# A change to a kernel

A Trainium2 kernel in Tile for eight cores. Each change is traced through the code before it is run; then its result is given, and at the end why.

## The inputs

From the reference program:

~~~python
D_MODEL = 1024
BATCH = 1
SEQ = 512
DEPTH = 2
D_BRANCH = 512
D_MIX = 3 * D_BRANCH
A_HEADS = 4
A_QK_DIM = 64
A_V_DIM = 2 * A_QK_DIM
A_QK_COLS = A_HEADS * 2 * A_QK_DIM
A_V_COLS = A_HEADS * A_V_DIM
B_HEADS = 4
B_QK_DIM = 64
B_V_DIM = 128
B_QK_COLS = B_HEADS * B_QK_DIM
B_V_COLS = B_HEADS * B_V_DIM
RET_CHUNK = 128
ROPE_BASE = 10000.0
C_GROUPS = 4
C_GROUP_DIM = D_BRANCH // C_GROUPS
POOL_WINDOWS = (2, 4, 8, 16)
NUM_BUCKETS = 32
MAX_DISTANCE = 128
Q_BLOCK = 128
EPS = 1e-6
COLUMN_SIZES = (A_QK_COLS, A_QK_COLS, A_V_COLS, D_BRANCH,
                B_QK_COLS, B_QK_COLS, B_V_COLS, D_BRANCH,
                D_BRANCH, D_BRANCH)
D_IN = 2 * A_QK_COLS + A_V_COLS + 2 * B_QK_COLS + B_V_COLS + 4 * D_BRANCH
kernel_name = "hybrid_diffattn_retention_pool_encoder"
_drawn_inputs = setup_float32
def setup_float32(seed: int = 0) -> dict:
    key = jax.random.key(0)
    ks = jax.random.split(key, 11)
    x = jax.random.normal(ks[0], (BATCH, SEQ, D_MODEL), jnp.float32)
    norm_w = 1.0 + 0.05 * jax.random.normal(ks[1], (DEPTH, D_MODEL), jnp.float32)
    w_in = jax.random.normal(ks[2], (DEPTH, D_MODEL, D_IN), jnp.float32) * D_MODEL ** -0.5
    diff_lambda = 0.1 * jax.random.normal(ks[3], (DEPTH, 4, A_QK_DIM), jnp.float32)
    diff_subln_w = 1.0 + 0.05 * jax.random.normal(ks[4], (DEPTH, A_V_DIM), jnp.float32)
    e = jnp.stack([5.0 + jnp.arange(B_HEADS, dtype=jnp.float32),
                   5.5 + jnp.arange(B_HEADS, dtype=jnp.float32)])
    ret_decay_logit = (jnp.log(jnp.power(2.0, e) - 1.0)[None]
                       + 0.05 * jax.random.normal(ks[5], (DEPTH, 2, B_HEADS), jnp.float32))
    pool_w = jax.random.normal(ks[6], (DEPTH, C_GROUPS, C_GROUP_DIM, C_GROUP_DIM), jnp.float32) * C_GROUP_DIM ** -0.5
    pool_scale = 0.5 + 0.1 * jax.random.normal(ks[7], (DEPTH, D_BRANCH), jnp.float32)
    w_out = jax.random.normal(ks[8], (DEPTH, D_MIX, D_MODEL), jnp.float32) * D_MIX ** -0.5
    rel_bias = 0.1 * jax.random.normal(ks[9], (NUM_BUCKETS, A_HEADS), jnp.float32)
    final_norm_w = 1.0 + 0.05 * jax.random.normal(ks[10], (D_MODEL,), jnp.float32)
    return {'x': x, 'norm_w': norm_w, 'w_in': w_in, 'diff_lambda': diff_lambda,
            'diff_subln_w': diff_subln_w, 'ret_decay_logit': ret_decay_logit,
            'pool_w': pool_w, 'pool_scale': pool_scale, 'w_out': w_out,
            'rel_bias': rel_bias, 'final_norm_w': final_norm_w}
def setup_float32(seed=0):
    import zlib
    import numpy as np
    out = dict(_drawn_inputs(seed))
    spreads = {}
    factors = {'diff_lambda': 4.214, 'diff_subln_w': 3.336}
    for name, (base, spread) in spreads.items():
        noise = np.random.default_rng([zlib.crc32(name.encode()), seed]).standard_normal(out[name].shape)
        drawn = base * np.exp(spread * noise) if base else spread * noise
        out[name] = __import__('jax').numpy.asarray(drawn.astype(out[name].dtype))
    for name, factor in factors.items():
        out[name] = (out[name] * factor).astype(out[name].dtype)
    return out
def setup_inputs():
    return {k: jnp.asarray(v).astype(jnp.bfloat16) for k, v in setup_float32(0).items()}
~~~

## The kernel

This version passes the check below. Parts that the changes do not touch are left out, as marked.

~~~python
import math
import ml_dtypes
import numpy as np
from concourse import bass, mybir
from concourse.libnrt import (
    PhysicalAddress,
    get_dma_mask_from_physical,
    logical_to_physical_core_id,
)
from concourse.kernels.custom_comms.operand import DstId, remote_transfer
A = mybir.ActivationFunctionType
OP = mybir.AluOpType
AX = mybir.AxisListType
BF = mybir.dt.bfloat16
F32 = mybir.dt.float32
I16 = mybir.dt.int16
EPS = 1e-6
OFF = dict(aq=0, ak=512, av=1024, ag=1536, bq=2048, bk=2304, bv=2560, bg=3072, cu=3584, cg=4096)
def input_shard_spec():
    heads = ("core_b", "hbm")
    return {
        "x": (None, "core_a", None),
        "rel_bias": (None, heads),
        "pool_w": (None, heads, None, None),
        "pool_scale": (None, heads),
        "ret_decay_logit": (None, None, heads),
    }
def _bucket(d):
    half, exact = 16, 8
    n = np.abs(d)
    nf = np.maximum(n, 1).astype(np.float32)
    large = exact + (np.log(nf / np.float32(exact)) / np.float32(math.log(128 / exact))
                     * np.float32(half - exact)).astype(np.int32)
    large = np.minimum(large, half - 1)
    return np.where(d > 0, half, 0) + np.where(n < exact, n, large)
def _constants():
    bf = ml_dtypes.bfloat16
    eye = np.eye(128, dtype=np.float32)
    pair = (np.arange(128)[:, None] % 64 == np.arange(128)[None, :] % 64) * 0.125
    cc = np.concatenate([eye, eye[::-1], pair], 1)
    cb = np.zeros((8, 128, 1024), np.float32)
    for c in range(8):
        j, h = c % 4, c // 4
        w = (2, 4, 8, 16)[j]
        s = np.arange(256) + 256 * h
        lo = np.clip(s - w // 2, 0, 512)
        hi = np.clip(s + (w - w // 2), 0, 512)
        inv = 1.0 / (hi - lo)
        for b in range(4):
            base = 256 * h + 128 * b if b < 2 else 256 * (1 - h) + 128 * (b - 2)
            sp = np.arange(128)[:, None] + base
            cb[c, :, b * 256:(b + 1) * 256] = ((sp >= lo) & (sp < hi)) * inv - (sp == s)
    cf = np.zeros((2, 128, 259), np.float32)
    theta = 1.0 / (10000.0 ** np.linspace(0.0, 1.0, 32))
    for h in range(2):
# ... lines 56 to 65 left out
def _masks(ps, pds):
    n = len(pds)
    per = min(16 // n, 8)
    taken, out = 0, [0] * n
    order = sorted(range(n), key=lambda i: bin(get_dma_mask_from_physical(ps, pds[i])).count("1"))
    for i in order:
        free = get_dma_mask_from_physical(ps, pds[i]) & ~taken
        mine = [e for e in range(16) if free >> e & 1][:per]
        assert len(mine) == per
        out[i] = sum(1 << e for e in mine)
        taken |= out[i]
    return out
def _exchange(tc, cc, sem, sends, done):
    for arm in tc.SwitchCoreId([mybir.EngineType.Pool], n=512):
        r = arm.logical % 8
        todo = sends(r)
        pds = [logical_to_physical_core_id(arm.logical - r + d, arm.node_id_4, trn_type="TRN2") for d, _, _ in todo]
        transfers = []
        for pd, mask, (_, src, dst) in zip(pds, _masks(arm.pa.phys, pds), todo):
            pa = PhysicalAddress.from_phys(pd)
            transfers.append(remote_transfer(dst_ids=[DstId(rid=pa.rid, pnc=pa.pnc)], dma_engine_mask=mask,
                                             remote_sem=sem.sem, src=src, dst=dst))
        cc.remote_dma_fused(transfers, local_sem=done)
def kernel(tc, ins, outs):
    with tc.manual_schedule():
        _kernel(tc, ins, outs)
def _kernel(tc, ins, outs):
# ... lines 93 to 98 left out
    scr = nc.dram_tensor("bias_scr", [1, 1024], BF)
    with (tc.sbuf_pool(name="sbuf", bufs=1) as pool, tc.sbuf_pool(name="work", bufs=2) as work,
          tc.psum_pool(name="ps", bufs=4) as pp, tc.psum_pool(name="ps2", bufs=2) as pp2):
        def T(shape, dt, name):
            return pool.tile(shape, dt, name=name)
        def bank(name, dt=F32):
            n = 512 if dt == F32 else 1024
            return pp.tile([128, n], dt, name=name, tag="bank")
        def pair_bank(name):
            return pp2.tile([128, 2, 512], F32, name=name, tag="pair")
        pid = nc.sync.partition_id()
        j = nc.sync.snap(pid % 4)
        h = nc.sync.snap(pid // 4)
        PK = [T([128, 512], BF, f"pk{l}") for l in range(2)]
        PV = [[T([128, 384], BF, f"pv{l}{b}") for b in range(2)] for l in range(2)]
        MX0 = [T([128, 4, 256], BF, f"mx0{i}") for i in range(3)]
        MX1 = [T([128, 4, 64], BF, f"mx1{i}") for i in range(3)]
        XR1 = T([128, 8, 64], BF, "xr1t")
        XT1 = [T([128, 4, 256], BF, f"xt1{i}") for i in range(2)]
        ST = T([4, 256], F32, "st")
        OB = T([128, 8, 512], BF, "OB")
        shared = [t[:] for t in (*PK, *PV[0], *PV[1], *MX0, *MX1, *XT1, XR1, ST, OB)]
        xr = [T([128, 1024], BF, f"xr{b}") for b in range(2)]
        CC = T([128, 384], BF, "CC")
        PR = T([40, 128], BF, "PR")
# ... lines 124 to 143 left out
        nc.gpsimd.dma_start(out=PR[22:30, 0:64], in_=ins["diff_lambda"].rearrange("l a d -> (l a) d"))
        nc.gpsimd.dma_start(out=PR[32:40], in_=ins["final_norm_w"].rearrange("(k p) -> k p", p=128))
        W = [{n: T([128, 8, w], BF, f"W{n}{l}") for n, w in
              (("ak", 128), ("bk", 128), ("aq", 128), ("bq", 128), ("vu", 384), ("ag", 128), ("bg", 128), ("cg", 128))}
             for l in range(2)]
        def wload(l, name, tile=None, dst=0, width=128, ks=slice(0, 8)):
            src = ins["w_in"][l, :, bass.ds(j * width + OFF[name], width)].rearrange("(k p) f -> p k f", p=128)
            return nc.sync.dma_start(out=W[l][tile or name][:, ks, dst:dst + width], in_=src[:, ks])
        nc.sync.dma_start(out=oh_s[:], in_=oh_d[bass.ds(h, 1)].rearrange("o p f -> p (o f)"))
        wload(0, "ak")
        wload(0, "bk", width=64)
        CF = T([128, 259], F32, "CF")
        nc.sync.dma_start(out=CF[:], in_=cf_d[bass.ds(h, 1)].rearrange("o p f -> p (o f)"))
        wload(0, "aq")
        wload(0, "bq", width=64)
        ident = CC[:, 0:128]
        flip = CC[:, 128:256]
        dup = CC[:, 256:384]
        tab = CF[:, 0:256]
# ... lines 163 to 168 left out
        nc.vector.memset(OB[0:64], 0.0)
        def keep_warm(n, dst=None):
            dst = bank("wps")[:] if dst is None else dst
            for _ in range(n):
                nc.tensor.matmul(dst, warm[:, 0:128], warm[:, 0:dst.shape[1]], start=True, stop=True)
        keep_warm(7)
        gs = T([1, 1024], BF, "gs")
        gp = pair_bank("gp")
        for i in range(2):
            nc.tensor.matmul(gp[0:1, i], rb[:], oh_s[:, 512 * i:512 * i + 512], start=True, stop=True)
        da, db = T([128, 384], F32, "da"), T([128, 384], F32, "db")
# ... lines 180 to 198 left out
        TB = T([128, 2, 384], BF, "TB")
# ... lines 200 to 202 left out
        XT0 = T([128, 8, 256], BF, "xt0")
        tps = [bank("tp", BF), bank("tp", BF)]
        def transpose_x(b):
            for k in range(8):
                nc.tensor.transpose(tps[k // 4][:, 256 * (k % 4) + 128 * b:256 * (k % 4) + 128 * b + 128],
                                    xr[b][:, 128 * k:128 * k + 128], ident)
# ... lines 209 to 214 left out
                nc.vector.tensor_scalar(XT0[:, k], src, nwf[:, k:k + 1], 0.0, op0=OP.mult, op1=OP.add)
            else:
                nc.scalar.activation(XT0[:, k], src, A.Copy, scale=nwf[:, k:k + 1])
        def dupcols(l, n, eng):
            eng.tensor_copy(W[l][n][:, :, 64:96], W[l][n][:, :, 32:64])
            eng.tensor_copy(W[l][n][:, :, 96:128], W[l][n][:, :, 0:32])
        dupcols(0, "bk", nc.vector)
        nc.vector.tensor_scalar(da[:], dd[:], 0.0, 0.0, op0=OP.max, op1=OP.add)
        nc.vector.tensor_scalar(db[:], dd[:], -1.0, 0.0, op0=OP.mult, op1=OP.max)
        bulk = []
        def in_turn(dma, after=None):
            if len(bulk) >= 4:
                after = bulk[-4]
            if after is not None:
                tc.add_manual_dep(dma.ins, after.ins.name,
                                  mybir.DependencyInfo(mybir.DependencyClass.Sync, mybir.DependencyReason.DATA), reason="load order")
            bulk.append(dma)
        def gate_loads(l, after=None):
            for name in (("cu",) if l else ()) + ("bg", "cg", "ag"):
                to = W[l]["vu"][:, :, 256:384] if name == "cu" else W[l][name][:]
                src = ins["w_in"][l, :, bass.ds(j * 128 + OFF[name], 128)].rearrange("(k p) f -> p k f", p=128)
                for k in (0, 4):
                    in_turn(nc.sync.dma_start(out=to[:, k:k + 4], in_=src[:, k:k + 4]), after)
                    after = None
        gate_loads(0)
        CB = T([128, 1024], BF, "CB")
        in_turn(nc.sync.dma_start(out=CB[:], in_=cb_d[bass.ds(pid, 1)].rearrange("o p f -> p (o f)")))
        pw = T([128, 2, 128], BF, "pw")
        in_turn(nc.sync.dma_start(out=pw[:], in_=ins["pool_w"].rearrange("l o c d -> c (l o) d")))
        xc = T([128, 2, 256], BF, "xc")
        in_turn(nc.sync.dma_start(out=xc[:], in_=ins["x"][0, :, bass.ds(j * 256, 256)].rearrange("(b p) d -> p b d", p=128)))
        WO0 = T([128, 12, 256], BF, "WO0")
        for i in (2, 0, 1):
            in_turn(nc.sync.dma_start(out=WO0[:, 4 * i:4 * i + 4],
                                      in_=ins["w_out"][0, 512 * i:512 * i + 512, bass.ds(j * 256, 256)].rearrange("(k p) f -> p k f", p=128)))
        for name, tile, dst, width in (("ak", "ak", 0, 128), ("bk", "bk", 0, 64), ("aq", "aq", 0, 128), ("bq", "bq", 0, 64),
                                       ("av", "vu", 0, 128), ("bv", "vu", 128, 128)):
            src = ins["w_in"][1, :, bass.ds(j * width + OFF[name], width)].rearrange("(k p) f -> p k f", p=128)
            for k in range(0, 8, 4 if width == 128 else 8):
                e = k + (4 if width == 128 else 8)
                in_turn(nc.sync.dma_start(out=W[1][tile][:, k:e, dst:dst + width], in_=src[:, k:e]))
        DT = [T([128, 2, 384], F32, f"DT{l}") for l in range(2)]
        PT = T([128, 40], F32, "PT")
        nlam = T([128, 2], F32, "nlam")
        swl = T([128, 2], F32, "swl")
        lg = T([128, 2, 2], F32, "lg")
        lamp = T([64, 2, 2], F32, "lamp")
        lgo = T([128, 2, 2], F32, "lgo")
        def small_parameters():
            pr = bank("pr", BF)
            nc.tensor.transpose(pr[:, 0:40], PR[:, :], ident[0:40, 0:40])
            nc.vector.tensor_copy(PT[:], pr[:, 0:40])
            lv = PT[0:64, 22:30].rearrange("p (l a) -> p l a", l=2)
            nc.vector.tensor_mul(lamp[:], lv[:, :, 0::2], lv[:, :, 1::2])
        def lambdas():
            lps = bank("lps")
            nc.tensor.matmul(lps[:, 0:4], onesf[0:64, :], lamp[:].rearrange("p l a -> p (l a)"), start=True, stop=True)
            lame = T([128, 2, 2], F32, "lame")
            nc.scalar.activation(lame[:].rearrange("p l a -> p (l a)"), lps[:, 0:4], A.Exp)
            nc.gpsimd.tensor_sub(nlam[:], lame[:, :, 1], lame[:, :, 0])
            for l in range(2):
                li = 0.8 - 0.6 * math.exp(-0.3 * l)
                nc.gpsimd.tensor_scalar(nlam[:, l:l + 1], nlam[:, l:l + 1], -li, 0.0, op0=OP.add, op1=OP.add)
                nc.gpsimd.tensor_scalar(swl[:, l:l + 1], PT[:, 16 + l:17 + l], 1.0 - li, 0.0, op0=OP.mult, op1=OP.add)
        def decay_start(l):
            nc.gpsimd.tensor_scalar(DT[l][:, 0], db[:], lg[:, l, 1:2], 0.0, op0=OP.mult, op1=OP.add)
        def decay_tables(l):
            nc.vector.scalar_tensor_tensor(DT[l][:, 0], da[:], lg[:, l, 0:1], DT[l][:, 0], op0=OP.mult, op1=OP.add)
            nc.scalar.activation(DT[l][:, 0], DT[l][:, 0], A.Exp)
            nc.scalar.activation(DT[l][:, 1], dd[:], A.Exp, scale=lgo[:, l, 0:1], bias=lgo[:, l, 1:2])
# ... lines 285 to 288 left out
        def decay_parameters():
            nc.gpsimd.tensor_scalar(lg[:], dl[:], 0.0, 0.0, op0=OP.min, op1=OP.add)
            nc.gpsimd.tensor_sub(lg[:], lg[:], lgn[:])
            lsel = T([128, 2, 2], F32, "lsel")
            nc.gpsimd.tensor_mul(lsel[:], lg[:], CF[:, 257:259].unsqueeze(1).broadcast_to([128, 2, 2]))
            lown = T([128, 2], F32, "lown")
            nc.gpsimd.tensor_add(lown[:], lsel[:, :, 0], lsel[:, :, 1])
            nc.gpsimd.tensor_scalar(lgo[:, :, 0], lown[:], CF[:, 256:257], 0.0, op0=OP.mult, op1=OP.add)
            nc.gpsimd.tensor_scalar(lgo[:, :, 1], lown[:], 256.0, 0.0, op0=OP.mult, op1=OP.add)
        with tc.collective(replica_groups=[list(range(8))], shared_outs=shared, sems=20) as cc:
            S = list(cc.sems)
            def layer(l, xt, order, stats, send_mixed, hooks, also_send):
                Wl = W[l]
                EK = T([128, 512], BF, f"ek{l}")
                EV = [T([128, 384], BF, f"ev{l}{b}") for b in range(2)]
                def projT(dst, w, between=None):
                    for n, k in enumerate(order):
                        if n == 4 and between is not None:
                            between()
                        nc.tensor.matmul(dst, Wl[w][:, k], xt(k), start=n == 0, stop=n == 7)
                ka, kb = bank("ka"), bank("kb")
                scales = []
                projT(ka[:, 0:256], "ak", lambda: scales.extend(stats()))
                rb_, rc_, tabr = scales
                projT(kb[:, 0:256], "bk")
                def scaled(dst, src, c=1.0):
                    if rb_ is None:
                        nc.vector.tensor_scalar(dst, src, c, 0.0, op0=OP.mult, op1=OP.add)
                    else:
                        nc.vector.scalar_tensor_tensor(dst, src, c, rb_[:], op0=OP.mult, op1=OP.mult)
                scaled(EK[:, 0:256], ka[:, 0:256])
                hooks[3]()
                nc.vector.tensor_mul(EK[:, 256:512], kb[:, 0:256], tabr)
                _exchange(tc, cc, S[2 * l], lambda r: [(r ^ 4, EK[:], PK[l][:])], S[14])
                cc.wait_inc(S[2 * l], 8, acquire=[PK[l][:]])
                qp, qbp = bank("qp"), bank("qbp")
                projT(qp[:, 0:256], "aq")
                projT(qbp[:, 0:256], "bq")
                qa = T([128, 256], BF, "qa")
                scaled(qa[:], qp[:, 0:256], 0.125)
                qb0 = T([128, 256], BF, "qb0")
                nc.vector.tensor_mul(qb0[:], qbp[:, 0:256], tabr)
                hooks[0]()
                def vu_half(b):
                    pv = bank("pvp")
                    for n, k in enumerate(order):
                        nc.tensor.matmul(pv[:, 0:384], xt(k)[:, 128 * b:128 * b + 128], Wl["vu"][:, k], start=n == 0, stop=n == 7)
                    if rc_ is None:
                        nc.scalar.copy(EV[b][:], pv[:, 0:384])
                    else:
                        nc.scalar.activation(EV[b][:], pv[:, 0:384], A.Copy, scale=rc_[:, b:b + 1])
                def send_values(b):
                    sem = S[2 * l + 1] if b else S[17 + l]
                    _exchange(tc, cc, sem, lambda r: [(r ^ 4, EV[b][:], PV[l][b][:])], S[14])
                    cc.wait_inc(sem, 8, acquire=[PV[l][b][:]])
                KX, VX = (EK, PK[l]), (EV, PV[l])
                sds = [T([128, 2, 256], BF, f"sd{a}") for a in range(2)]
                sps = []
                def retention_scores(a):
                    sps.append(bank("sp"))
                    for s, b in enumerate((1, 0)):
                        nc.tensor.matmul(sps[a][:, 256 * s:256 * s + 256], KX[a][:, 256 + 128 * b:384 + 128 * b], qb[:], start=True, stop=True)
                def retention_decay(a):
                    d0 = DT[l][:, a, 0:256]
                    decay = bass.AP(tensor=d0.tensor, offset=d0.offset, ap=[list(d0.ap[0]), [128, 2], [1, 256]])
                    nc.vector.tensor_mul(sds[a][:], sps[a][:].rearrange("p (s q) -> p s q", s=2), decay)
                mx = T([128, 2, 2, 2], F32, "mx")
                l1 = [pair_bank("l1"), pair_bank("l1")]
                def logits(a):
                    for u in range(2):
                        for m in range(2):
                            nc.tensor.matmul(l1[u][:, m, 256 * a:256 * a + 256], flip, TB[:, a, 128 - 128 * u:384 - 128 * u],
                                             start=True, stop=False)
                        for m in range(2):
                            nc.tensor.matmul(l1[u][:, m, 256 * a:256 * a + 256], qa[64 * m:64 * m + 64, 128 * u:128 * u + 128],
                                             KX[a][64 * m:64 * m + 64, 0:256], start=False, stop=True)
                        nc.vector.reduce_max(mx[:, u, :, a], l1[u][:, :, 256 * a:256 * a + 256], axis=AX.X)
                        if a == 1:
                            nc.vector.tensor_reduce(nmx[:, u], mx[:, u], axis=AX.X, op=OP.max, negate=True)
                nmx = T([128, 2, 2], F32, "nmx")
                P = [T([128, 2, 512], BF, f"P{u}") for u in range(2)]
                sm = T([128, 2, 2], F32, "sm")
                D = [T([128, 2, 128], BF, f"D{u}") for u in range(2)]
                def softmax_exp(u):
                    for m in range(2):
                        nc.scalar.activation(P[u][:, m], l1[u][:, m], A.Exp, bias=nmx[:, u, m:m + 1], accum_out=sm[:, u, m:m + 1])
                aT = pair_bank("aT")
                aT4 = aT[:].rearrange("p a (b q) -> p (a b) q", b=2)
                aTs = T([128, 4, 256], BF, "aTs")
                def diagonals(u):
                    nc.vector.reciprocal(sm[:, u], sm[:, u])
                    nc.vector.tensor_mul(sm[:, u, 1:2], sm[:, u, 1:2], nlam[:, l:l + 1])
                    for m in range(2):
                        nc.vector.tensor_scalar(D[u][:, m], ident, sm[:, u, m:m + 1], 0.0, op0=OP.mult, op1=OP.add)
                def combine(u):
                    for kb_ in range(4):
                        for m in range(2):
                            nc.tensor.matmul(aT4[:, kb_, 128 * u:128 * u + 128], P[u][:, m, 128 * kb_:128 * kb_ + 128], D[u][:, m],
                                             start=m == 0, stop=m == 1)
                    nc.vector.tensor_copy(aTs[:, :, 128 * u:128 * u + 128], aT4[:, :, 128 * u:128 * u + 128])
                logits(0)
                qdp = bank("qdp")
                nc.tensor.matmul(qdp[:, 0:256], dup, qb0[:], start=True, stop=True)
                qb = T([128, 256], BF, "qb")
# ... lines 393 to 398 left out
                def gate(i, w):
                    gps[i] = bank(f"g{w}")
                    projT(gps[i][:, 0:256], w)
                def gate_act(i):
                    nc.scalar.activation(gn[:, i], gn[:, i], A.Exp, scale=-1.0)
                    nc.scalar.activation(gn[:, i], gn[:, i], A.Ln, bias=1.0)
                    nc.scalar.activation(gn[:, i], gn[:, i], A.Exp, scale=-1.0)
                def gate_evac(i):
                    scaled(g[:, i], gps[i][:, 0:256])
                    nc.vector.tensor_scalar(gn[:, i], g[:, i], -44.0, 0.0, op0=OP.max, op1=OP.add)
                    gate_act(i)
                vu_half(0)
                send_values(0)
# ... lines 412 to 424 left out
                gate_evac(2)
                combine(1)
                pc = bank("pc")
                for b in range(4):
                    nc.tensor.matmul(pc[:, 0:256], VX[b // 2][b % 2][:, 256:384], CB[:, 256 * b:256 * b + 256], start=b == 0, stop=b == 3)
                pcs = T([128, 256], BF, "pcs")
                nc.vector.tensor_copy(pcs[:], pc[:, 0:256])
                gate(0, "ag")
# ... lines 433 to 472 left out
            def quad(r):
                return [r - r % 4 + i for i in range(4)]
            def sender(first, dst):
                def send(br, mix):
                    _exchange(tc, cc, S[first + br], lambda r: [(d, mix[:], dst[br][:, r % 4]) for d in quad(r)], S[14])
                    cc.wait_inc(S[first + br], 16, acquire=[dst[br][:]])
                return send
            def nothing():
                pass
            layer(0, lambda k: XT0[:, k], range(8), lambda: (None, None, tab), sender(4, MX0),
                  (lambda: (decay_parameters(), decay_start(0), small_parameters()), lambda: (lambdas(), decay_tables(0)), nothing, lambda: dupcols(0, "bq", nc.vector)), nothing)
            for n in ("bk", "bq"):
                dupcols(1, n, nc.gpsimd)
            decay_start(1)
            decay_tables(1)
            xo = [bank("xo0"), bank("xo1")]
            for d in range(2):
# ... lines 490 to 504 left out
            def send_input(d):
                _exchange(tc, cc, S[7 + d], lambda r: [(q, xb[d][:], XT1[d][:, r % 4]) for q in quad(r)], S[14])
                cc.wait_inc(S[7 + d], 16, acquire=[XT1[d][:]])
# ... lines 508 to 515 left out
            _exchange(tc, cc, S[9], lambda r: [(d, sts[:], ST[r % 4:r % 4 + 1]) for d in quad(r)], S[14])
            cc.wait_inc(S[9], 16, acquire=[ST[:]])
            send_input(1)
            for d in range(2):
                moved = nc.vector.tensor_copy(xw[:, :, d], xo[d][:, 0:256].rearrange("p (i s) -> p i s", i=4))
            del bulk[:]
            gate_loads(1, moved)
            keep_warm(5)
            def stats1():
                rbp = bank("rbp")
                nc.tensor.matmul(rbp[:, 0:256], onesf[0:4, :], ST[:], start=True, stop=True)
                rb1 = T([128, 256], F32, "rb1")
                nc.scalar.activation(rb1[:], rbp[:, 0:256], A.Ln, bias=eps[:], scale=1.0 / 1024)
                nc.scalar.activation(rb1[:], rb1[:], A.Exp, scale=-0.5)
                rcp = bank("rcp")
                for b in range(2):
                    nc.tensor.matmul(rcp[:, b:b + 1], ST[:, 128 * b:128 * b + 128], onesf[0:4, 0:1], start=True, stop=True)
                rc1 = T([128, 2], F32, "rc1")
                nc.scalar.activation(rc1[:], rcp[:, 0:2], A.Ln, bias=eps[:], scale=1.0 / 1024)
                nc.scalar.activation(rc1[:], rc1[:], A.Exp, scale=-0.5)
                tabr = T([128, 256], F32, "tabr")
                nc.vector.tensor_mul(tabr[:], tab, rb1[:])
                return rb1, rc1, tabr[:]
            def send1(br, mix):
                _exchange(tc, cc, S[10 + br], lambda r: [(d, mix[:, 64 * i:64 * i + 64], MX1[br][:, r % 4]) for i, d in enumerate(quad(r))], S[14])
                cc.wait_inc(S[10 + br], 16, acquire=[MX1[br][:]])
            def send_residual():
                _exchange(tc, cc, S[15], lambda r: [(d, xw[:, i], XR1[:, 2 * (r % 4):2 * (r % 4) + 2]) for i, d in enumerate(quad(r))], S[14])
                cc.wait_inc(S[15], 16, acquire=[XR1[:]])
            WO1 = T([128, 12, 1024], BF, "WO1")
            def last_weights():
                for i in range(8, 20):
                    k = i % 12
                    in_turn(nc.sync.dma_start(out=WO1[:, k], in_=ins["w_out"][1, 128 * k:128 * k + 128]))
            layer(1, lambda k: XT1[k % 2][:, k // 2], (0, 2, 4, 6, 1, 3, 5, 7), stats1, send1,
                  (last_weights, nothing, nothing, nothing), send_residual)
            fo = [bank("fo0"), bank("fo1")]
            for k in range(8):
                nc.tensor.matmul(fo[k // 4][:, 64 * (k % 4):64 * (k % 4) + 64], ident, XR1[:, k],
# ... lines 555 to 562 left out
            fsq = T([128, 8, 64], BF, "fsq")
            fow = T([128, 8, 64], BF, "fow")
            part = [fo[d][:, 0:256].rearrange("p (k r) -> p k r", k=4) for d in range(2)]
            for e in range(2):
                nc.scalar.activation(fsq[:, 4 * e:4 * e + 4], part[e], A.Square)
                d = 1 - e
                nc.vector.tensor_mul(fow[:, 4 * d:4 * d + 4], part[d], PT[:, 32 + 4 * d:36 + 4 * d].unsqueeze(2).broadcast_to([128, 4, 64]))
            fps = bank("fps")
            ftp = [bank(f"ftp{c}", BF) for c in range(2)]
# ... lines 572 to 584 left out
            for arm in tc.SwitchCoreId([mybir.EngineType.Pool], n=512):
                r = arm.logical % 8
                pa = PhysicalAddress.from_phys(logical_to_physical_core_id(arm.logical - r, arm.node_id_4, trn_type="TRN2"))
                eng = [e for e in range(16) if get_dma_mask_from_physical(arm.pa.phys, pa.phys) >> e & 1][-8:]
                for p, sem in ((0, 13), (32, 19)):
                    cc.remote_dma_fused([remote_transfer(dst_ids=[DstId(rid=pa.rid, pnc=pa.pnc)], dma_engine_mask=sum(1 << e for e in eng),
                                                         remote_sem=S[sem].sem, src=fin[p:p + 32], dst=OB[p:p + 32, r])], local_sem=S[14])
                if r == 0:
                    cc.wait_inc(S[13], 64, acquire=[OB[0:32]])
                    cc.wait_inc(S[19], 64, acquire=[OB[32:64]])
            cc.remote_dma_broadcast_einops(OB[64:128], fin[64:128], remote_sem=S[16], repeat="R p f -> S p R f")
            cc.wait_inc(S[16], 16, acquire=[OB[64:128]])
            cc.wait_inc(S[14], 10 * 16 + 8 * 8, acquire_for_writing=[fin[:]], block_collective=True)
        ov = outs[0][0].rearrange("(h j p) (c f) -> c h p j f", h=2, j=4, c=2)
        for c, p, n in ((0, 0, 32), (0, 32, 32), (1, 0, 64)):
            for hh in range(2):
                eng = nc.sync if hh == 0 else nc.scalar
                eng.dma_start(out=ov[c, hh, p:p + n], in_=OB[64 * c + p:64 * c + p + n, 4 * hh:4 * hh + 4])
~~~

## The check

Each version is built for the chip and then run in the instruction-level simulator with its race detector on. The run must end, and the outputs must be finite and agree with the reference within bounds. A version can fail by a data race, a semaphore race, a deadlock, NaN or inf, wrong values, a read of memory that it has not written, or a refusal by the build. The simulator fills memory that was never written with NaN and refuses most reads of bytes that still belong to an earlier tile. Tile gives a tile its slot at its first write; tiles of one tag take their slots in the order in which the code first writes them, while other ready work may be reordered; a deadlock over slots is found when the kernel is built.

## Change 1, to the kernel above

~~~diff
--- before.py
+++ after.py
@@ -38,7 +38,7 @@
     eye = np.eye(128, dtype=np.float32)
     pair = (np.arange(128)[:, None] % 64 == np.arange(128)[None, :] % 64) * 0.125
     cc = np.concatenate([eye, eye[::-1], pair], 1)
-    cb = np.zeros((8, 128, 1024), np.float32)
+    cb = np.zeros((8, 128, 320), np.float32)
     for c in range(8):
         j, h = c % 4, c // 4
         w = (2, 4, 8, 16)[j]
@@ -46,10 +46,12 @@
         lo = np.clip(s - w // 2, 0, 512)
         hi = np.clip(s + (w - w // 2), 0, 512)
         inv = 1.0 / (hi - lo)
-        for b in range(4):
+        at = 0
+        for b, first, n in ((0, 0, 144), (1, 112, 144), (2, 240, 16), (3, 0, 16)):
             base = 256 * h + 128 * b if b < 2 else 256 * (1 - h) + 128 * (b - 2)
             sp = np.arange(128)[:, None] + base
-            cb[c, :, b * 256:(b + 1) * 256] = ((sp >= lo) & (sp < hi)) * inv - (sp == s)
+            cb[c, :, at:at + n] = (((sp >= lo) & (sp < hi)) * inv - (sp == s))[:, first:first + n]
+            at += n
     cf = np.zeros((2, 128, 259), np.float32)
     theta = 1.0 / (10000.0 ** np.linspace(0.0, 1.0, 32))
     for h in range(2):
@@ -109,7 +111,7 @@
         pid = nc.sync.partition_id()
         j = nc.sync.snap(pid % 4)
         h = nc.sync.snap(pid // 4)
-        PK = [T([128, 512], BF, f"pk{l}") for l in range(2)]
+        PK = [[T([128, 256], BF, f"pk{l}{i}") for i in range(2)] for l in range(2)]
         PV = [[T([128, 384], BF, f"pv{l}{b}") for b in range(2)] for l in range(2)]
         MX0 = [T([128, 4, 256], BF, f"mx0{i}") for i in range(3)]
         MX1 = [T([128, 4, 64], BF, f"mx1{i}") for i in range(3)]
@@ -117,7 +119,7 @@
         XT1 = [T([128, 4, 256], BF, f"xt1{i}") for i in range(2)]
         ST = T([4, 256], F32, "st")
         OB = T([128, 8, 512], BF, "OB")
-        shared = [t[:] for t in (*PK, *PV[0], *PV[1], *MX0, *MX1, *XT1, XR1, ST, OB)]
+        shared = [t[:] for t in (*PK[0], *PK[1], *PV[0], *PV[1], *MX0, *MX1, *XT1, XR1, ST, OB)]
         xr = [T([128, 1024], BF, f"xr{b}") for b in range(2)]
         CC = T([128, 384], BF, "CC")
         PR = T([40, 128], BF, "PR")
@@ -144,18 +146,18 @@
         nc.gpsimd.dma_start(out=PR[22:30, 0:64], in_=ins["diff_lambda"].rearrange("l a d -> (l a) d"))
         nc.gpsimd.dma_start(out=PR[32:40], in_=ins["final_norm_w"].rearrange("(k p) -> k p", p=128))
         W = [{n: T([128, 8, w], BF, f"W{n}{l}") for n, w in
-              (("ak", 128), ("bk", 128), ("aq", 128), ("bq", 128), ("vu", 384), ("ag", 128), ("bg", 128), ("cg", 128))}
+              (("ak", 128), ("bkq", 128), ("aq", 128), ("vu", 384), ("ag", 128), ("bg", 128), ("cg", 128))}
              for l in range(2)]
         def wload(l, name, tile=None, dst=0, width=128, ks=slice(0, 8)):
             src = ins["w_in"][l, :, bass.ds(j * width + OFF[name], width)].rearrange("(k p) f -> p k f", p=128)
             return nc.sync.dma_start(out=W[l][tile or name][:, ks, dst:dst + width], in_=src[:, ks])
         nc.sync.dma_start(out=oh_s[:], in_=oh_d[bass.ds(h, 1)].rearrange("o p f -> p (o f)"))
         wload(0, "ak")
-        wload(0, "bk", width=64)
+        wload(0, "bk", "bkq", 0, 64)
+        wload(0, "bq", "bkq", 64, 64)
         CF = T([128, 259], F32, "CF")
         nc.sync.dma_start(out=CF[:], in_=cf_d[bass.ds(h, 1)].rearrange("o p f -> p (o f)"))
         wload(0, "aq")
-        wload(0, "bq", width=64)
         ident = CC[:, 0:128]
         flip = CC[:, 128:256]
         dup = CC[:, 256:384]
@@ -171,6 +173,11 @@
             dst = bank("wps")[:] if dst is None else dst
             for _ in range(n):
                 nc.tensor.matmul(dst, warm[:, 0:128], warm[:, 0:dst.shape[1]], start=True, stop=True)
+        DKQ = T([128, 2, 128], BF, "DKQ")
+        pick = ident.rearrange("p (a d) -> p a d", a=2)
+        nc.gpsimd.tensor_copy(DKQ[:, :, 0:64], pick)
+        nc.gpsimd.tensor_copy(DKQ[:, :, 64:96], pick[:, :, 32:64])
+        nc.gpsimd.tensor_copy(DKQ[:, :, 96:128], pick[:, :, 0:32])
         keep_warm(7)
         gs = T([1, 1024], BF, "gs")
         gp = pair_bank("gp")
@@ -215,12 +222,9 @@
                 nc.vector.tensor_scalar(XT0[:, k], src, nwf[:, k:k + 1], 0.0, op0=OP.mult, op1=OP.add)
             else:
                 nc.scalar.activation(XT0[:, k], src, A.Copy, scale=nwf[:, k:k + 1])
-        def dupcols(l, n, eng):
-            eng.tensor_copy(W[l][n][:, :, 64:96], W[l][n][:, :, 32:64])
-            eng.tensor_copy(W[l][n][:, :, 96:128], W[l][n][:, :, 0:32])
-        dupcols(0, "bk", nc.vector)
         nc.vector.tensor_scalar(da[:], dd[:], 0.0, 0.0, op0=OP.max, op1=OP.add)
         nc.vector.tensor_scalar(db[:], dd[:], -1.0, 0.0, op0=OP.mult, op1=OP.max)
+        BANDS = ((0, 0, 0, 144, 0), (0, 1, 112, 144, 144), (1, 0, 240, 16, 288), (1, 1, 0, 16, 304))
         bulk = []
         def in_turn(dma, after=None):
             if len(bulk) >= 4:
@@ -237,7 +241,7 @@
                     in_turn(nc.sync.dma_start(out=to[:, k:k + 4], in_=src[:, k:k + 4]), after)
                     after = None
         gate_loads(0)
-        CB = T([128, 1024], BF, "CB")
+        CB = T([128, 320], BF, "CB")
         in_turn(nc.sync.dma_start(out=CB[:], in_=cb_d[bass.ds(pid, 1)].rearrange("o p f -> p (o f)")))
         pw = T([128, 2, 128], BF, "pw")
         in_turn(nc.sync.dma_start(out=pw[:], in_=ins["pool_w"].rearrange("l o c d -> c (l o) d")))
@@ -247,12 +251,14 @@
         for i in (2, 0, 1):
             in_turn(nc.sync.dma_start(out=WO0[:, 4 * i:4 * i + 4],
                                       in_=ins["w_out"][0, 512 * i:512 * i + 512, bass.ds(j * 256, 256)].rearrange("(k p) f -> p k f", p=128)))
-        for name, tile, dst, width in (("ak", "ak", 0, 128), ("bk", "bk", 0, 64), ("aq", "aq", 0, 128), ("bq", "bq", 0, 64),
-                                       ("av", "vu", 0, 128), ("bv", "vu", 128, 128)):
-            src = ins["w_in"][1, :, bass.ds(j * width + OFF[name], width)].rearrange("(k p) f -> p k f", p=128)
-            for k in range(0, 8, 4 if width == 128 else 8):
-                e = k + (4 if width == 128 else 8)
-                in_turn(nc.sync.dma_start(out=W[1][tile][:, k:e, dst:dst + width], in_=src[:, k:e]))
+        def second_loads(names, after=None):
+            for name, tile, dst, width in names:
+                src = ins["w_in"][1, :, bass.ds(j * width + OFF[name], width)].rearrange("(k p) f -> p k f", p=128)
+                for k in range(0, 8, 4 if width == 128 else 8):
+                    e = k + (4 if width == 128 else 8)
+                    in_turn(nc.sync.dma_start(out=W[1][tile][:, k:e, dst:dst + width], in_=src[:, k:e]), after)
+                    after = None
+        second_loads((("ak", "ak", 0, 128), ("bk", "bkq", 0, 64), ("bq", "bkq", 64, 64), ("aq", "aq", 0, 128)))
         DT = [T([128, 2, 384], F32, f"DT{l}") for l in range(2)]
         PT = T([128, 40], F32, "PT")
         nlam = T([128, 2], F32, "nlam")
@@ -277,7 +283,7 @@
                 nc.gpsimd.tensor_scalar(nlam[:, l:l + 1], nlam[:, l:l + 1], -li, 0.0, op0=OP.add, op1=OP.add)
                 nc.gpsimd.tensor_scalar(swl[:, l:l + 1], PT[:, 16 + l:17 + l], 1.0 - li, 0.0, op0=OP.mult, op1=OP.add)
         def decay_start(l):
-            nc.gpsimd.tensor_scalar(DT[l][:, 0], db[:], lg[:, l, 1:2], 0.0, op0=OP.mult, op1=OP.add)
+            return nc.gpsimd.tensor_scalar(DT[l][:, 0], db[:], lg[:, l, 1:2], 0.0, op0=OP.mult, op1=OP.add)
         def decay_tables(l):
             nc.vector.scalar_tensor_tensor(DT[l][:, 0], da[:], lg[:, l, 0:1], DT[l][:, 0], op0=OP.mult, op1=OP.add)
             nc.scalar.activation(DT[l][:, 0], DT[l][:, 0], A.Exp)
@@ -295,39 +301,58 @@
             nc.gpsimd.tensor_add(lown[:], lsel[:, :, 0], lsel[:, :, 1])
             nc.gpsimd.tensor_scalar(lgo[:, :, 0], lown[:], CF[:, 256:257], 0.0, op0=OP.mult, op1=OP.add)
             nc.gpsimd.tensor_scalar(lgo[:, :, 1], lown[:], 256.0, 0.0, op0=OP.mult, op1=OP.add)
-        with tc.collective(replica_groups=[list(range(8))], shared_outs=shared, sems=20) as cc:
+        BT = [T([128, 512], BF, f"BT{u}") for u in range(2)]
+        def bias_tables():
+            for u in range(2):
+                bt = bank("bt")
+                for a in range(2):
+                    nc.tensor.matmul(bt[:, 256 * a:256 * a + 256], flip, TB[:, a, 128 - 128 * u:384 - 128 * u], start=True, stop=True)
+                nc.scalar.copy(BT[u][:], bt[:])
+        with tc.collective(replica_groups=[list(range(8))], shared_outs=shared, sems=22) as cc:
             S = list(cc.sems)
             def layer(l, xt, order, stats, send_mixed, hooks, also_send):
                 Wl = W[l]
-                EK = T([128, 512], BF, f"ek{l}")
+                EK = [T([128, 256], BF, f"ek{l}{i}") for i in range(2)]
                 EV = [T([128, 384], BF, f"ev{l}{b}") for b in range(2)]
-                def projT(dst, w, between=None):
-                    for n, k in enumerate(order):
-                        if n == 4 and between is not None:
-                            between()
+                def projT(dst, w, ns=range(8)):
+                    for n in ns:
+                        k = order[n]
                         nc.tensor.matmul(dst, Wl[w][:, k], xt(k), start=n == 0, stop=n == 7)
-                ka, kb = bank("ka"), bank("kb")
-                scales = []
-                projT(ka[:, 0:256], "ak", lambda: scales.extend(stats()))
-                rb_, rc_, tabr = scales
-                projT(kb[:, 0:256], "bk")
+                ka, kq, qp = bank("ka"), bank("kq"), bank("qp")
+                todo = ((ka, "ak"), (kq, "bkq"), (qp, "aq"))
+                if l == 0:
+                    for dst, w in todo:
+                        projT(dst[:, 0:256], w)
+                    rb_, rc_ = stats()
+                else:
+                    for dst, w in todo[:2]:
+                        projT(dst[:, 0:256], w, range(4))
+                    rb_, rc_ = stats()
+                    projT(qp[:, 0:256], "aq", range(4))
+                    for dst, w in todo:
+                        projT(dst[:, 0:256], w, range(4, 8))
                 def scaled(dst, src, c=1.0):
                     if rb_ is None:
                         nc.vector.tensor_scalar(dst, src, c, 0.0, op0=OP.mult, op1=OP.add)
                     else:
                         nc.vector.scalar_tensor_tensor(dst, src, c, rb_[:], op0=OP.mult, op1=OP.mult)
-                scaled(EK[:, 0:256], ka[:, 0:256])
-                hooks[3]()
-                nc.vector.tensor_mul(EK[:, 256:512], kb[:, 0:256], tabr)
-                _exchange(tc, cc, S[2 * l], lambda r: [(r ^ 4, EK[:], PK[l][:])], S[14])
-                cc.wait_inc(S[2 * l], 8, acquire=[PK[l][:]])
-                qp, qbp = bank("qp"), bank("qbp")
-                projT(qp[:, 0:256], "aq")
-                projT(qbp[:, 0:256], "bq")
+                def send_keys(i):
+                    sem = S[20 + l] if i else S[2 * l]
+                    _exchange(tc, cc, sem, lambda r: [(r ^ 4, EK[i][:], PK[l][i][:])], S[14])
+                    cc.wait_inc(sem, 8, acquire=[PK[l][i][:]])
+                scaled(EK[0][:], ka[:, 0:256])
+                send_keys(0)
+                kqs = T([128, 256], BF, "kqs")
+                scaled(kqs[:], kq[:, 0:256])
                 qa = T([128, 256], BF, "qa")
                 scaled(qa[:], qp[:, 0:256], 0.125)
+                kd, qd = bank("kd"), bank("qd")
+                nc.tensor.matmul(kd[:, 0:256], DKQ[:, 0], kqs[:], start=True, stop=True)
+                nc.tensor.matmul(qd[:, 0:256], DKQ[:, 1], kqs[:], start=True, stop=True)
+                nc.vector.tensor_mul(EK[1][:], kd[:, 0:256], tab)
+                send_keys(1)
                 qb0 = T([128, 256], BF, "qb0")
-                nc.vector.tensor_mul(qb0[:], qbp[:, 0:256], tabr)
+                nc.vector.tensor_mul(qb0[:], qd[:, 0:256], tab)
                 hooks[0]()
                 def vu_half(b):
                     pv = bank("pvp")
@@ -347,7 +372,7 @@
                 def retention_scores(a):
                     sps.append(bank("sp"))
                     for s, b in enumerate((1, 0)):
-                        nc.tensor.matmul(sps[a][:, 256 * s:256 * s + 256], KX[a][:, 256 + 128 * b:384 + 128 * b], qb[:], start=True, stop=True)
+                        nc.tensor.matmul(sps[a][:, 256 * s:256 * s + 256], KX[a][1][:, 128 * b:128 * b + 128], qb[:], start=True, stop=True)
                 def retention_decay(a):
                     d0 = DT[l][:, a, 0:256]
                     decay = bass.AP(tensor=d0.tensor, offset=d0.offset, ap=[list(d0.ap[0]), [128, 2], [1, 256]])
@@ -357,21 +382,22 @@
                 def logits(a):
                     for u in range(2):
                         for m in range(2):
-                            nc.tensor.matmul(l1[u][:, m, 256 * a:256 * a + 256], flip, TB[:, a, 128 - 128 * u:384 - 128 * u],
-                                             start=True, stop=False)
+                            nc.tensor.matmul(l1[u][:, m, 256 * a:256 * a + 256], qa[64 * m:64 * m + 64, 128 * u:128 * u + 128],
+                                             KX[a][0][64 * m:64 * m + 64], start=True, stop=True)
                         for m in range(2):
-                            nc.tensor.matmul(l1[u][:, m, 256 * a:256 * a + 256], qa[64 * m:64 * m + 64, 128 * u:128 * u + 128],
-                                             KX[a][64 * m:64 * m + 64, 0:256], start=False, stop=True)
-                        nc.vector.reduce_max(mx[:, u, :, a], l1[u][:, :, 256 * a:256 * a + 256], axis=AX.X)
+                            nc.vector.tensor_tensor_reduce(lo[u][:, m, 256 * a:256 * a + 256], l1[u][:, m, 256 * a:256 * a + 256],
+                                                           BT[u][:, 256 * a:256 * a + 256], 1.0, mx[:, u, m, 0:1] if a else -3.0e38,
+                                                           op0=OP.add, op1=OP.max, accum_out=mx[:, u, m, a:a + 1])
                         if a == 1:
-                            nc.vector.tensor_reduce(nmx[:, u], mx[:, u], axis=AX.X, op=OP.max, negate=True)
+                            nc.vector.tensor_scalar(nmx[:, u], mx[:, u, :, 1], -1.0, 0.0, op0=OP.mult, op1=OP.add)
+                lo = [T([128, 2, 512], F32, f"lo{u}") for u in range(2)]
                 nmx = T([128, 2, 2], F32, "nmx")
                 P = [T([128, 2, 512], BF, f"P{u}") for u in range(2)]
                 sm = T([128, 2, 2], F32, "sm")
                 D = [T([128, 2, 128], BF, f"D{u}") for u in range(2)]
                 def softmax_exp(u):
                     for m in range(2):
-                        nc.scalar.activation(P[u][:, m], l1[u][:, m], A.Exp, bias=nmx[:, u, m:m + 1], accum_out=sm[:, u, m:m + 1])
+                        nc.scalar.activation(P[u][:, m], lo[u][:, m], A.Exp, bias=nmx[:, u, m:m + 1], accum_out=sm[:, u, m:m + 1])
                 aT = pair_bank("aT")
                 aT4 = aT[:].rearrange("p a (b q) -> p (a b) q", b=2)
                 aTs = T([128, 4, 256], BF, "aTs")
@@ -386,6 +412,8 @@
                             nc.tensor.matmul(aT4[:, kb_, 128 * u:128 * u + 128], P[u][:, m, 128 * kb_:128 * kb_ + 128], D[u][:, m],
                                              start=m == 0, stop=m == 1)
                     nc.vector.tensor_copy(aTs[:, :, 128 * u:128 * u + 128], aT4[:, :, 128 * u:128 * u + 128])
+                if l == 0:
+                    bias_tables()
                 logits(0)
                 qdp = bank("qdp")
                 nc.tensor.matmul(qdp[:, 0:256], dup, qb0[:], start=True, stop=True)
@@ -400,12 +428,15 @@
                     gps[i] = bank(f"g{w}")
                     projT(gps[i][:, 0:256], w)
                 def gate_act(i):
-                    nc.scalar.activation(gn[:, i], gn[:, i], A.Exp, scale=-1.0)
+                    nc.scalar.activation(gn[:, i], g[:, i], A.Exp, scale=-1.0)
                     nc.scalar.activation(gn[:, i], gn[:, i], A.Ln, bias=1.0)
                     nc.scalar.activation(gn[:, i], gn[:, i], A.Exp, scale=-1.0)
                 def gate_evac(i):
-                    scaled(g[:, i], gps[i][:, 0:256])
-                    nc.vector.tensor_scalar(gn[:, i], g[:, i], -44.0, 0.0, op0=OP.max, op1=OP.add)
+                    if rb_ is None:
+                        nc.vector.tensor_scalar(g[:, i], gps[i][:, 0:256], -44.0, 0.0, op0=OP.max, op1=OP.add)
+                    else:
+                        nc.vector.tensor_mul(g[:, i], gps[i][:, 0:256], rb_[:])
+                        nc.vector.tensor_scalar(g[:, i], g[:, i], -44.0, 0.0, op0=OP.max, op1=OP.add)
                     gate_act(i)
                 vu_half(0)
                 send_values(0)
@@ -425,8 +456,9 @@
                 gate_evac(2)
                 combine(1)
                 pc = bank("pc")
-                for b in range(4):
-                    nc.tensor.matmul(pc[:, 0:256], VX[b // 2][b % 2][:, 256:384], CB[:, 256 * b:256 * b + 256], start=b == 0, stop=b == 3)
+                for a, b, lo, n, at in BANDS:
+                    nc.tensor.matmul(pc[:, lo:lo + n], VX[a][b][:, 256:384], CB[:, at:at + n], start=at == 0, stop=at == 304,
+                                     skip_group_check=True)
                 pcs = T([128, 256], BF, "pcs")
                 nc.vector.tensor_copy(pcs[:], pc[:, 0:256])
                 gate(0, "ag")
@@ -479,11 +511,9 @@
                 return send
             def nothing():
                 pass
-            layer(0, lambda k: XT0[:, k], range(8), lambda: (None, None, tab), sender(4, MX0),
-                  (lambda: (decay_parameters(), decay_start(0), small_parameters()), lambda: (lambdas(), decay_tables(0)), nothing, lambda: dupcols(0, "bq", nc.vector)), nothing)
-            for n in ("bk", "bq"):
-                dupcols(1, n, nc.gpsimd)
-            decay_start(1)
+            layer(0, lambda k: XT0[:, k], range(8), lambda: (None, None), sender(4, MX0),
+                  (lambda: (decay_parameters(), decay_start(0), small_parameters()), lambda: (lambdas(), decay_tables(0)), nothing), nothing)
+            second_loads((("av", "vu", 0, 128), ("bv", "vu", 128, 128)), decay_start(1))
             decay_tables(1)
             xo = [bank("xo0"), bank("xo1")]
             for d in range(2):
@@ -522,20 +552,18 @@
             gate_loads(1, moved)
             keep_warm(5)
             def stats1():
-                rbp = bank("rbp")
+                rst = pair_bank("rst")
+                rbp, rcp = rst[:, 0], rst[:, 1]
                 nc.tensor.matmul(rbp[:, 0:256], onesf[0:4, :], ST[:], start=True, stop=True)
                 rb1 = T([128, 256], F32, "rb1")
                 nc.scalar.activation(rb1[:], rbp[:, 0:256], A.Ln, bias=eps[:], scale=1.0 / 1024)
                 nc.scalar.activation(rb1[:], rb1[:], A.Exp, scale=-0.5)
-                rcp = bank("rcp")
                 for b in range(2):
                     nc.tensor.matmul(rcp[:, b:b + 1], ST[:, 128 * b:128 * b + 128], onesf[0:4, 0:1], start=True, stop=True)
                 rc1 = T([128, 2], F32, "rc1")
                 nc.scalar.activation(rc1[:], rcp[:, 0:2], A.Ln, bias=eps[:], scale=1.0 / 1024)
                 nc.scalar.activation(rc1[:], rc1[:], A.Exp, scale=-0.5)
-                tabr = T([128, 256], F32, "tabr")
-                nc.vector.tensor_mul(tabr[:], tab, rb1[:])
-                return rb1, rc1, tabr[:]
+                return rb1, rc1
             def send1(br, mix):
                 _exchange(tc, cc, S[10 + br], lambda r: [(d, mix[:, 64 * i:64 * i + 64], MX1[br][:, r % 4]) for i, d in enumerate(quad(r))], S[14])
                 cc.wait_inc(S[10 + br], 16, acquire=[MX1[br][:]])
@@ -548,7 +576,7 @@
                     k = i % 12
                     in_turn(nc.sync.dma_start(out=WO1[:, k], in_=ins["w_out"][1, 128 * k:128 * k + 128]))
             layer(1, lambda k: XT1[k % 2][:, k // 2], (0, 2, 4, 6, 1, 3, 5, 7), stats1, send1,
-                  (last_weights, nothing, nothing, nothing), send_residual)
+                  (last_weights, nothing, nothing), send_residual)
             fo = [bank("fo0"), bank("fo1")]
             for k in range(8):
                 nc.tensor.matmul(fo[k // 4][:, 64 * (k % 4):64 * (k % 4) + 64], ident, XR1[:, k],
@@ -563,9 +591,8 @@
             fsq = T([128, 8, 64], BF, "fsq")
             fow = T([128, 8, 64], BF, "fow")
             part = [fo[d][:, 0:256].rearrange("p (k r) -> p k r", k=4) for d in range(2)]
-            for e in range(2):
-                nc.scalar.activation(fsq[:, 4 * e:4 * e + 4], part[e], A.Square)
-                d = 1 - e
+            for d in range(2):
+                nc.scalar.activation(fsq[:, 4 * d:4 * d + 4], part[d], A.Square)
                 nc.vector.tensor_mul(fow[:, 4 * d:4 * d + 4], part[d], PT[:, 32 + 4 * d:36 + 4 * d].unsqueeze(2).broadcast_to([128, 4, 64]))
             fps = bank("fps")
             ftp = [bank(f"ftp{c}", BF) for c in range(2)]
@@ -586,17 +613,17 @@
                 r = arm.logical % 8
                 pa = PhysicalAddress.from_phys(logical_to_physical_core_id(arm.logical - r, arm.node_id_4, trn_type="TRN2"))
                 eng = [e for e in range(16) if get_dma_mask_from_physical(arm.pa.phys, pa.phys) >> e & 1][-8:]
-                for p, sem in ((0, 13), (32, 19)):
-                    cc.remote_dma_fused([remote_transfer(dst_ids=[DstId(rid=pa.rid, pnc=pa.pnc)], dma_engine_mask=sum(1 << e for e in eng),
-                                                         remote_sem=S[sem].sem, src=fin[p:p + 32], dst=OB[p:p + 32, r])], local_sem=S[14])
+                cc.remote_dma_fused([remote_transfer(dst_ids=[DstId(rid=pa.rid, pnc=pa.pnc)], dma_engine_mask=sum(1 << e for e in eng),
+                                                     remote_sem=S[13 if r < 4 else 19].sem, src=fin[0:64], dst=OB[0:64, r])], local_sem=S[14])
                 if r == 0:
-                    cc.wait_inc(S[13], 64, acquire=[OB[0:32]])
-                    cc.wait_inc(S[19], 64, acquire=[OB[32:64]])
+                    cc.wait_inc(S[13], 32, acquire=[OB[0:64, 0:4]])
+                    cc.wait_inc(S[19], 32, acquire=[OB[0:64, 4:8]])
             cc.remote_dma_broadcast_einops(OB[64:128], fin[64:128], remote_sem=S[16], repeat="R p f -> S p R f")
             cc.wait_inc(S[16], 16, acquire=[OB[64:128]])
-            cc.wait_inc(S[14], 10 * 16 + 8 * 8, acquire_for_writing=[fin[:]], block_collective=True)
+            cc.wait_inc(S[14], 10 * 16 + 10 * 8, acquire_for_writing=[fin[:]], block_collective=True)
         ov = outs[0][0].rearrange("(h j p) (c f) -> c h p j f", h=2, j=4, c=2)
-        for c, p, n in ((0, 0, 32), (0, 32, 32), (1, 0, 64)):
-            for hh in range(2):
-                eng = nc.sync if hh == 0 else nc.scalar
-                eng.dma_start(out=ov[c, hh, p:p + n], in_=OB[64 * c + p:64 * c + p + n, 4 * hh:4 * hh + 4])
+        nc.sync.dma_start(out=ov[0, 0, :, 0], in_=fin[0:64])
+        nc.scalar.dma_start(out=ov[1, 0, :, 0], in_=fin[64:128])
+        for c in range(2):
+            nc.sync.dma_start(out=ov[c, 0, :, 1:4], in_=OB[64 * c:64 * c + 64, 1:4])
+            nc.scalar.dma_start(out=ov[c, 1], in_=OB[64 * c:64 * c + 64, 4:8])
~~~

### Trace

1. Hunks in order.
   - `_constants`: `cb` goes from 1024 to 320 columns, in four bands.
   - `PK` is split into two 256-column tiles per layer, and `shared` follows.
   - `W`: "bk" and "bq" merge into "bkq", with `bq` at columns 64:128.
   - `DKQ` is added, built by three gpsimd copies; `dupcols` goes.
   - `BANDS` is added; `CB` is [128, 320]; `second_loads` is added.
   - `decay_start` returns its instruction.
   - `bias_tables` fills `BT`; the collective takes 22 semaphores.
   - Layer start: `EK` split, `send_keys`, `kqs`, banks `ka kq qp kd qd`.
   - `logits`: bias added by `tensor_tensor_reduce` into `lo`; `softmax_exp` reads `lo`.
   - Gates clamp `g`; `pc` uses bands.
   - `stats1` uses pair bank `rst`; `hooks` has three entries.
   - The order of the `tensor_mul` into `fow` changes.
   - Final gather: one send per core, S[13] or S[19]; the S[14] total and the output DMAs change.

2. Bands. The widest window takes sources s-8 to s+7. Block 0 (local 0..127) reaches s at most 135, inside 0:144. Block 1 (128..255) reaches down to s=121, inside 112:256. With h=0, block 2 begins at 256 and reaches s from 249, inside 240:256. With h=1, block 3 ends one token before the half and reaches local s up to 7, inside 0:16. The remaining block is zero in each case. The widths 144+144+16+16 make 320, and offsets 0, 144, 288, 304 match `BANDS`.

3. Does partial overlap in `pc` add correctly? `start=at == 0` marks only the first matmul. The Trainium skill's PSUM page says that this clears the whole bank's bits over the quadrants written and sets those of the written columns. Columns 0:144 are then set. The second matmul adds on 112:144 and overwrites 144:256. The third adds on 240:256, the fourth on 0:16. Each column gets its sum.

4. That loop rebinds `lo`, which is also the list of logit tiles in `layer`. Is the list used afterwards? `logits` and `softmax_exp` are its readers. `combine(1)` needs `P[1]`, so `softmax_exp(1)` comes earlier. `combine` and `diagonals` do not name `lo`. Layer 1 makes a new list. No printed use follows.

5. `DKQ`. `pick[p,a,d]` is `ident[p,64a+d]`. Output rows 0:64 of `kd` are `kqs` 0:64, rows 64:96 are 32:64, rows 96:128 are 0:32: the layout of the removed `dupcols`. With a=1 the rows come from 64:128, where `wload(0, "bq", "bkq", 64, 64)` and its layer-1 twin write. The gpsimd copies touch only SBUF. `kqs` carries `rb_` in layer 1, so the plain `tab` replaces `tabr` properly.

6. Banks of tag "bank" (four slots). Layer 0 first writes `ka`, `kq`, `qp`, `kd`, `qd`. `qd` needs the slot of `ka`, freed by `scaled(EK[0][:], ...)`, which waits for nothing later. In layer 1, `xo` is freed by the `moved` copies and the warm bank by its matmuls; `ka`, `kq` and `qp` accumulate in turn in three separate banks. `rst` takes a pair slot, freed by the `rc1` activation before both `l1` tiles are needed. No cycle appears.

7. `bias_tables`. Each half of `bt` is a complete one-matmul group, so the second start clears only bits, not the first half's data. `flip` permutes bf16 values, so `BT` loses nothing. `tensor_tensor_reduce` has one PSUM input and one SBUF input, within VectorE's limit. For a=0 the seed is -3.0e38; for a=1 it is the first maximum, so `mx[:, u, :, 1]` is the maximum of both halves. The scalar read after the previous accumulator write is tracked by tile. `lo` is fully written, in both halves, before the Exp.

8. Smaller places. `second_loads` passes `after`, but `bulk` already holds four or more entries, so `in_turn` replaces it with `bulk[-4]`; only order is affected. `g` clamped at -44 changes a product that is practically zero. ACT and VectorE now both read `part[d]`; these are tracked reads of one bank, which tile serializes. SBUF grows by about 5 KiB (`lo` 8, `BT` 2, less weights and `CB`); the total cannot be formed from the printed lines.

9. Receive semaphores. `_masks` for one destination gives `per = min(16, 8) = 8`, so S[0], S[2], S[20], S[21] each get 8, against `wait_inc(sem, 8, ...)`. In the gather each core sends on 8 engines: r=0..3 give S[13] 32 and r=4..7 give S[19] 32. Both waits ask for 32. Index 21 fits `sems=22`.

10. S[14], the local completion count. First the version before the change. Four-way sends use 4 engines to each of 4 cores, 16 in all: three from `sender(4, MX0)`, two `send_input`, one of `sts`, three `send1`, one residual, ten in total. Eight-engine sends: one key and two value sends per layer, six; plus two `fin` sends, eight. The total 10 * 16 + 8 * 8 = 224 equals the old constant, so the accounting is complete, the left-out calls included.

11. The same count afterwards. The ten four-way sends are unchanged. Eight-engine sends: two key and two value sends per layer give eight. The loop `for p, sem in ((0, 13), (32, 19))` became one `cc.remote_dma_fused`, which gives one more. That is nine: 160 + 72 = 232. The new line is `cc.wait_inc(S[14], 10 * 16 + 10 * 8, ...)`, which asks for 240. Could another send supply 8? The einops broadcast names only `remote_sem=S[16]`, and it was outside the old balance too. Could the larger `fin[0:64]` count twice? Its mask still has eight engines, and the receive wait of 32 from four cores confirms 8 per send. Eight increments are therefore missing on every core.

12. Outputs. On core 0, `fin[0:64]` and `fin[64:128]` are its own rows (h=0, j=0); OB indices 1:4 and 4:8 cover the others under the acquired ranges. Shapes [64,512], [64,3,512] and [64,4,512] agree with `ov`.

13. Weighing. The arithmetic, bands, slots and receive counts close. The S[14] total does not: the two added key sends were counted, while the merged `fin` send was not subtracted. The wait at the collective's end stops at 232 of 240 on every core and every schedule. No earlier certain failure was found, so the forecast is that the run never finishes.

Verdict before the run: it deadlocks (chance of passing: 4 in 100).

### Result

The version deadlocked.

~~~text
concourse.bass_interp.DeadlockException: Deadlock detected!
 Core 5 deadlocked waiting for Sem97 (barrier_Pool_Activation_PE_DVE_SP_release), sem=0 is_ge 1 in instruction I-22452
 Core 5 deadlocked waiting for Sem97 (barrier_Pool_Activation_PE_DVE_SP_release), sem=0 is_ge 1 in instruction I-22454
~~~

## Trying a fix

Step 11 found it: S[14] gains 160 + 72 = 232, while the Pool wait with block_collective=True asks for 240. The printed barrier lines, Sem97 at 0 on core 5, fit engines waiting behind Pool; S[14] itself is not named there. The total must name nine eight-engine sends.

~~~diff
--- before.py
+++ after.py
@@ -621,5 +621,5 @@
             cc.remote_dma_broadcast_einops(OB[64:128], fin[64:128], remote_sem=S[16], repeat="R p f -> S p R f")
             cc.wait_inc(S[16], 16, acquire=[OB[64:128]])
-            cc.wait_inc(S[14], 10 * 16 + 10 * 8, acquire_for_writing=[fin[:]], block_collective=True)
+            cc.wait_inc(S[14], 10 * 16 + 9 * 8, acquire_for_writing=[fin[:]], block_collective=True)
         ov = outs[0][0].rearrange("(h j p) (c f) -> c h p j f", h=2, j=4, c=2)
         nc.sync.dma_start(out=ov[0, 0, :, 0], in_=fin[0:64])
~~~

The wait now asks for 232, exactly what ten four-way sends, four key sends, four value sends and one fin send add on every core. No send, buffer or space total changes. The receive counts of 8, 16 and 32 already match. The remaining risk is a race or a wrong value late in the kernel that the stall hid, such as in the new output DMAs or the banded sum; the trace gives no sign of one. Chance of passing: 90 in 100.

The patched version passed the check.

The stall at 240 and the pass at 232, with nothing else changed, bear out 232 as the whole of S[14]. The pass also shows that the stall hid no second fault the check can see; a chip was not tried. The patch cures the fault: it adds no order and keeps the split key sends and the merged `fin` send. The new bands, tables and output DMAs passed with it. The code shows no other place to mend.

## Why change 1 failed

A settled rule decides it: with `block_collective=True` `cc.wait_inc` runs as a Pool wait, so a total above what the sends supply stops Pool for good. Before the change, 224 announced met 224 sent.

A chip would hang too: the hang page of the Trainium skill lists unsatisfiable semaphore waits as a cause (not run).

The trace in hindsight. The forecast was right. Steps 10 and 11 decided it, and they hold. The stall at 240 and the pass at 232 together settle that the einops broadcast adds nothing to S[14]. The pass also settles, for the checker, step 7's "The scalar read after the previous accumulator write is tracked by tile" and step 8's SBUF doubt.

Step 6's "No cycle appears" is borne out: the build found no deadlock over slots. Which slot `qd` took is not printed. Step 10 covered the left-out lines only through the old total, which the run supports.

To carry over. When a change splits or merges remote sends that share one local completion semaphore, recount every increment against the total announced for it, here that of the blocking wait, starting from the balance of the passing version.
